# A change to a kernel

A Trainium2 kernel in Tile for eight cores. Each change is traced through the code before it is run; then its result is given, and at the end why.

## The inputs

From the reference program:

~~~python
D_MODEL = 1024
BATCH = 1
SEQ = 2048
DEPTH = 1
CHUNK = 64
RMS_EPS = 1e-6
GDN_HEADS = 8
GDN_DK = 128
GDN_DV = 128
GDN_CONV = 4
SWA_HEADS = 16
SWA_KV_HEADS = 2
SWA_HEAD_DIM = 64
SWA_WINDOW = 128
SWA_BAND_CHUNKS = SWA_WINDOW // CHUNK
REL_BUCKETS = 32
REL_MAX_DIST = 128
GDN_QK_W = GDN_HEADS * GDN_DK
GDN_V_W = GDN_HEADS * GDN_DV
GDN_CONV_CH = 2 * GDN_QK_W + GDN_V_W
SWA_Q_W = SWA_HEADS * SWA_HEAD_DIM
SWA_KV_W = SWA_KV_HEADS * SWA_HEAD_DIM
IN_SPLITS = (GDN_QK_W, GDN_QK_W, GDN_V_W, GDN_HEADS, GDN_HEADS, GDN_V_W,
             SWA_Q_W, SWA_KV_W, SWA_KV_W, SWA_Q_W, D_MODEL, D_MODEL)
D_IN = sum(IN_SPLITS)
SPLIT_POINTS = tuple(int(v) for v in np.cumsum(IN_SPLITS)[:-1])
kernel_name = "hybrid_gdn_swa_sink_gated_merge"
_drawn_inputs = setup_float32
def setup_float32(seed: int = 0) -> dict:
    key = jax.random.key(0)
    ks = jax.random.split(key, 14)
    f32 = jnp.float32
    nrm = jax.random.normal
    x = nrm(ks[0], (BATCH, SEQ, D_MODEL), f32)
    norm_w = 1.0 + 0.02 * nrm(ks[1], (DEPTH, D_MODEL), f32)
    w_in = nrm(ks[2], (DEPTH, D_MODEL, D_IN), f32) * D_MODEL ** -0.5
    conv_w = nrm(ks[3], (DEPTH, GDN_CONV, GDN_CONV_CH), f32) * GDN_CONV ** -0.5
    a_log = jnp.log(jax.random.uniform(ks[4], (DEPTH, GDN_HEADS), f32, minval=1.0, maxval=16.0))
    dt = jnp.exp(jax.random.uniform(ks[5], (DEPTH, GDN_HEADS), f32,
                                    minval=math.log(1e-3), maxval=math.log(1e-1)))
    dt_bias = dt + jnp.log(-jnp.expm1(-dt))
    gdn_norm_w = 1.0 + 0.02 * nrm(ks[6], (DEPTH, GDN_DV), f32)
    attn_sinks = nrm(ks[7], (DEPTH, SWA_HEADS), f32)
    w_o_a = nrm(ks[8], (DEPTH, GDN_V_W, D_MODEL), f32) * GDN_V_W ** -0.5
    w_o_b = nrm(ks[9], (DEPTH, SWA_Q_W, D_MODEL), f32) * SWA_Q_W ** -0.5
    w_out = nrm(ks[10], (DEPTH, D_MODEL, D_MODEL), f32) * D_MODEL ** -0.5
    rel_bias = 0.5 * nrm(ks[11], (REL_BUCKETS, SWA_HEADS), f32)
    final_norm_w = 1.0 + 0.02 * nrm(ks[12], (D_MODEL,), f32)
    return {"x": x, "norm_w": norm_w, "w_in": w_in, "conv_w": conv_w, "a_log": a_log,
            "dt_bias": dt_bias, "gdn_norm_w": gdn_norm_w, "attn_sinks": attn_sinks,
            "w_o_a": w_o_a, "w_o_b": w_o_b, "w_out": w_out, "rel_bias": rel_bias,
            "final_norm_w": final_norm_w}
def setup_float32(seed=0):
    import zlib
    import numpy as np
    out = dict(_drawn_inputs(seed))
    spreads = {}
    factors = {'norm_w': 4.999, 'gdn_norm_w': 8.0, 'attn_sinks': 8.0, 'final_norm_w': 2.887}
    for name, (base, spread) in spreads.items():
        noise = np.random.default_rng([zlib.crc32(name.encode()), seed]).standard_normal(out[name].shape)
        drawn = base * np.exp(spread * noise) if base else spread * noise
        out[name] = __import__('jax').numpy.asarray(drawn.astype(out[name].dtype))
    for name, factor in factors.items():
        out[name] = (out[name] * factor).astype(out[name].dtype)
    return out
def setup_inputs():
    return {k: jnp.asarray(v).astype(jnp.bfloat16) for k, v in setup_float32(0).items()}
~~~

## The kernel

This version passes the check below.

~~~python
import math
from contextlib import ExitStack
import ml_dtypes
import numpy as np
import concourse.bass as bass
from concourse import mybir
BF = mybir.dt.bfloat16
F32 = mybir.dt.float32
AF = mybir.ActivationFunctionType
ALU = mybir.AluOpType
GROUPS = [list(range(8))]
def input_shard_spec():
    return {}
def _rel_onehot():
    r = np.arange(192)
    rel = r - 127
    nb, max_exact = 16, 8
    ret = (rel > 0).astype(np.int32) * nb
    n = np.abs(rel)
    large = max_exact + (
        np.log(np.maximum(n, 1) / max_exact) / math.log(128 / max_exact) * (nb - max_exact)
    ).astype(np.int32)
    large = np.minimum(large, nb - 1)
    bucket = ret + np.where(n < max_exact, n, large)
    oh = np.zeros((128, 192), np.float32)
    oh[bucket, r] = 8.0
    return oh
def _consts():
    i = np.arange(128)
    ident = np.eye(128)
    upper = (i[:, None] <= i[None, :]).astype(np.float32)
    slow = (i[:, None] > i[None, :]).astype(np.float32)
    ones = np.ones((128, 128))
    neg = np.where(i[:, None] > i[None, :], -30000.0, 0.0)
    strict = (i[:, None] < i[None, :]).astype(np.float32)
    bd = ((i[:, None] // 64) == (i[None, :] // 64)).astype(np.float32)
    st = np.zeros((128, 128))
    st[:, :64] = (strict * bd)[:, :64] + (strict * bd)[:, 64:]
    st[:, 64:] = np.eye(128)[:, :64] + np.eye(128)[:, 64:]
    return np.concatenate([ident, upper, slow, ones, neg, st, _rel_onehot()], 1).astype(
        ml_dtypes.bfloat16
    )
def kernel(tc, ins, outs):
    nc = tc.nc
    x, w_in = ins["x"][0], ins["w_in"][0]
    w_oa, w_ob, w_out = ins["w_o_a"][0], ins["w_o_b"][0], ins["w_out"][0]
    out = outs[0][0]
    V, S, G, T, SP = nc.vector, nc.scalar, nc.gpsimd, nc.tensor, nc.sync
    cdram = nc.inline_tensor(_consts(), name="kconst")
    cm = np.zeros((8, 128), np.float32)
    cm[0, :64] = -1e30
    mdram = nc.inline_tensor(cm.astype(ml_dtypes.bfloat16), name="kmask")
    with ExitStack() as st:
        pool = lambda name, bufs, **kw: st.enter_context(tc.tile_pool(name=name, bufs=bufs, **kw))
        one = pool("one", 1)
        big = pool("big", 2)
        two = pool("two", 2)
        sm = pool("sm", 3)
        wst = pool("wst", 3)
        scratch = ExitStack()
        g1, g2 = (scratch.enter_context(tc.tile_pool(name=n, bufs=b)) for n, b in (("g1", 1), ("g2", 2)))
        dr = pool("dr", 1, space=bass.MemoryType.DRAM)
        pp = pool("pp", 1, space=bass.MemoryType.PSUM)
        pg = pool("pg", 3, space=bass.MemoryType.PSUM)
        pc = pool("pc", 1, space=bass.MemoryType.PSUM)
        po = pool("po", 1, space=bass.MemoryType.PSUM)
        pl = pool("pl", 2, space=bass.MemoryType.PSUM)
        def loc(shape=(128, 512), dt=F32):
            return pl.tile(list(shape), dt, name="loc", tag="loc")
        def gps(shape=(128, 512), dt=F32):
            return pg.tile(list(shape), dt, name="gps", tag="gps")
        def wchunk(load, after=None):
            t = wst.tile([128, 8, 512], BF, name="wchunk", tag="wchunk")
            if after is not None:
                hold(t[0:1, 0, 0:1], after)
            load(t)
            return t
        def hold(ap, after):
            V.tensor_copy(ap, after)
        def cols(c0):
            return lambda t: SP.dma_start(out=t[:], in_=w_in[:, c0 : c0 + 512].rearrange("(k p) c -> p k c", p=128))
        pid = SP.partition_id()
        xs = [one.tile([128, 1024], BF, name=f"x{s}", tag=f"xb{s}") for s in range(2)]
        cst = one.tile([128, 6 * 128 + 192], BF, name="cst")
        nrow = one.tile([8, 128], BF, name="nrow")
        SP.dma_start(out=xs[0][:], in_=x[bass.ds(pid * 128, 128), :])
        SP.dma_start(out=cst[:, 0:128], in_=cdram[:, 0:128])
        SP.dma_start(out=nrow[:], in_=ins["norm_w"][0].rearrange("(k p) -> k p", p=128))
        SP.dma_start(out=xs[1][:], in_=x[bass.ds(pid * 128 + 1024, 128), :])
        rows = one.tile([12, 128], BF, name="rows")
        for i in range(3):
            SP.dma_start(out=rows[4 * i : 4 * i + 4, :], in_=ins["conv_w"][0][:, bass.ds(pid * 128 + 1024 * i, 128)])
        wba = one.tile([128, 8, 16], BF, name="wba")
        SP.dma_start(out=wba[:], in_=w_in[:, 3072:3088].rearrange("(k p) c -> p k c", p=128))
        wg = [wchunk(cols(7440))]
        ident, upper, slow, ones, neg, blk = (cst[:, 128 * i : 128 * (i + 1)] for i in range(6))
        onehot = cst[0:32, 768 : 768 + 192]
        strict64, ident64 = (a.unsqueeze(1).to_broadcast([128, 8, 64]) for a in (blk[:, 0:64], blk[:, 64:128]))
        b4 = lambda ap: ap.unsqueeze(1).to_broadcast([128, 4, 128])
        mhalf = one.tile([128, 16], F32, name="mhalf")
        G.memset(mhalf[:], -0.5)
        prow = gps((128, 8), BF)
        T.transpose(prow[:], nrow[:], ident[0:8, 0:8])
        ncol = one.tile([128, 8], F32, name="ncol")
        V.tensor_copy(ncol[:], prow[:])
        nwb = ncol[:].unsqueeze(2).to_broadcast([128, 8, 128])
        hx = one.tile([128, 2, 8, 192], BF, name="hx")
        mine = [one.tile([128, 8, 128], BF, name=f"mine{s}", tag=f"mo{s}") for s in range(2)]
        every = [big.tile([128, 8, 8, 128], BF, name="ev", tag="big") for s in range(2)]
        def norm_t(xt, psum=gps):
            junk = one.tile([128, 1024], BF, name="junk", tag="junk")
            ss = sm.tile([128, 1], F32, name="ss")
            S.activation(junk[:], xt[:], AF.Square, accum_out=ss[:])
            s1 = sm.tile([128, 1], F32, name="s1")
            V.tensor_scalar(s1[:], ss[:], 1.0 / 1024, 1e-6, ALU.mult, ALU.add)
            r = sm.tile([128, 1], F32, name="r")
            G.tensor_tensor(r[:], s1[:], mhalf[:, 0:1], ALU.pow)
            xn = two.tile([128, 1024], BF, name="xn", tag="xn")
            V.tensor_scalar(xn[:], xt[:], r[:], None, ALU.mult)
            ps = psum((128, 8, 128), BF)
            for k in range(8):
                T.transpose(ps[:, k, :], xn[:, 128 * k : 128 * k + 128], ident)
            return ps
        def gather(s):
            with tc.collective(replica_groups=GROUPS, shared_outs=[every[s][:]], sems=1, stream=f"ev{s}") as cc:
                inc = cc.remote_dma_broadcast_einops(
                    every[s][:], mine[s][:], remote_sem=cc.sems[0], repeat="R p k f -> S p R k f"
                )
                cc.wait_inc(cc.sems[0], inc, acquire=[every[s][:]])
        def load_whd(i):
            c0 = (0, 1024, 2048, 3088)[i]
            SP.dma_start(
                out=whd[:, :, i, :], in_=w_in[:, bass.ds(pid * 128 + c0, 128)].rearrange("(k p) c -> p k c", p=128)
            )
        whd = one.tile([128, 8, 4, 128], BF, name="whd")
        load_whd(1)
        load_whd(0)
        SP.dma_start(out=cst[:, 128:], in_=cdram[:, 128:])
        adt = one.tile([128, 2], BF, name="adt")
        SP.dma_start(out=adt[:, 0:1], in_=ins["a_log"][0][bass.ds(pid, 1)].partition_broadcast(128))
        SP.dma_start(out=adt[:, 1:2], in_=ins["dt_bias"][0][bass.ds(pid, 1)].partition_broadcast(128))
        gw = one.tile([128, 128], BF, name="gw")
        SP.dma_start(out=gw[:], in_=ins["gdn_norm_w"][0].partition_broadcast(128))
        rel = one.tile([32, 16], BF, name="rel")
        SP.dma_start(out=rel[:], in_=ins["rel_bias"][:, :])
        wkv = one.tile([128, 8, 256], BF, name="wkv", tag="o1")
        ba_s = one.tile([128, 8, 4], F32, name="ba_s")
        for s in range(2):
            ps = norm_t(xs[s])
            if s == 0:
                V.tensor_tensor(mine[0][:, 0:5], ps[:, 0:5], nwb[:, 0:5], ALU.mult)
                for k in range(5, 8):
                    S.activation(mine[0][:, k], ps[:, k], AF.Copy, scale=ncol[:, k : k + 1])
                gather(0)
                V.tensor_copy(hx[:, 0, :, 64:192], mine[0][:])
            else:
                V.tensor_tensor(hx[:, 1, :, 64:192], ps[:], nwb, ALU.mult)
            psb = pl.tile([128, 16], F32, name="psb", tag="loc")
            for k in range(8):
                T.matmul(psb[:], lhsT=hx[:, s, k, 64:192], rhs=wba[:, k, :], start=k == 0, stop=k == 7)
            V.tensor_copy(ba_s[:, :, 2 * s : 2 * s + 2], psb[:].rearrange("p (t h) -> p h t", t=2))
        hold(whd[0:1, 0, 2, 0:1], every[0][0:1, 0, 0, 0:1])
        load_whd(2)
        ba = one.tile([128, 8, 4], F32, name="ba")
        with tc.collective(replica_groups=GROUPS, shared_outs=[ba[:]], sems=1, stream="ba") as cc:
            inc = cc.remote_dma_broadcast_einops(ba[:], ba_s[:], remote_sem=cc.sems[0], rearrange="R p S f -> S p R f")
            cc.wait_inc(cc.sems[0], inc, acquire=[ba[:]])
        prow = gps((128, 12), BF)
        T.transpose(prow[:], rows[:], ident[0:12, 0:12])
        ccol = one.tile([128, 12], F32, name="ccol")
        V.tensor_copy(ccol[:], prow[:])
        gw2 = one.tile([128, 128], BF, name="gw2")
        V.tensor_scalar(gw2[:], gw[:], 0.5, None, ALU.mult)
        ea = one.tile([128, 2], F32, name="ea")
        S.activation(ea[:, 0:1], adt[:, 0:1], AF.Exp)
        V.tensor_copy(ea[:, 1:2], adt[:, 1:2])
        wq = []
        def second_gather():
            z0 = state["zp"][0:1, 1, 3:4]
            wq.append(wchunk(cols(4112), z0))
            hold(whd[0:1, 0, 3, 0:1], z0)
            load_whd(3)
            wq.append(wchunk(cols(4112 + 512), z0))
            hold(mine[1][0:1, 0, 0:1], state["zp"][0:1, 1, 3:4])
            V.tensor_copy(mine[1][:], hx[:, 1, :, 64:192])
            gather(1)
        def decays():
            bav = ba[:].rearrange("p r (s t) -> p t s r", t=2)
            beta = one.tile([128, 2, 8], F32, name="beta")
            S.activation(beta[:], bav[:, 0], AF.Tanh, scale=0.5)
            V.tensor_scalar(beta[:], beta[:], 0.5, 0.5, ALU.mult, ALU.add)
            av = one.tile([128, 16], F32, name="av")
            V.tensor_scalar(av[:].rearrange("p (s r) -> p s r", s=2), bav[:, 1], ea[:, 1:2], None, ALU.add)
            e1 = one.tile([128, 16], F32, name="e1")
            V.scalar_tensor_tensor(e1[:], av[:], -1.0, av[:], ALU.mult, ALU.min)
            S.activation(e1[:], e1[:], AF.Exp)
            S.activation(e1[:], e1[:], AF.Ln, bias=1.0)
            gg = one.tile([128, 16], F32, name="gg")
            V.scalar_tensor_tensor(gg[:], av[:], 0.0, e1[:], ALU.max, ALU.add)
            V.tensor_scalar(gg[:], gg[:], ea[:, 0:1], -1.0, ALU.mult, ALU.mult)
            ghl = one.tile([128, 2, 16], BF, name="ghl")
            V.tensor_copy(ghl[:, 0, :], gg[:])
            V.tensor_tensor(ghl[:, 1, :], gg[:], ghl[:, 0, :], ALU.subtract)
            ps = gps((128, 3, 16))
            for i, m in enumerate((upper, slow, ones)):
                T.matmul(ps[:, i, :], lhsT=m, rhs=ghl[:, 0, :], start=True, stop=False)
                T.matmul(ps[:, i, :], lhsT=m, rhs=ghl[:, 1, :], start=False, stop=True)
            egs = one.tile([128, 3, 16], F32, name="egs")
            S.activation(egs[:], ps[:], AF.Exp)
            return beta, ghl, egs
        att = {}
        def att_loads():
            after = state["zp"][0:1, 1, 3:4]
            def t_(shape, name, **kw):
                t = one.tile(shape, BF, name=name, **kw)
                hold(t[0:1, 0:1], after)
                return t
            xh = t_([128, 1024], "xh", tag="o0")
            SP.dma_start(out=xh[0:64, :], in_=x[bass.ds(((pid * 2 + 31) % 32) * 64, 64), :])
            hold(xh[64:65, 0:1], state["zp"][64:65, 1, 3:4])
            SP.dma_start(out=xh[64:128, :], in_=x[bass.ds(pid * 128 + 960, 64), :])
            hold(wkv[0:1, 0, 0:1], after)
            SP.dma_start(out=wkv[:], in_=w_in[:, 5136:5392].rearrange("(k p) c -> p k c", p=128))
            snk = t_([128, 8], "snk")
            sk2 = ins["attn_sinks"][0].rearrange("(b par) -> par b", par=2)
            with nc.allow_non_contiguous_dma(reason="16 sink values"):
                for par in range(2):
                    SP.dma_start(out=snk[64 * par : 64 * par + 64, :], in_=sk2[par].partition_broadcast(64))
            mrow = t_([128, 128], "mrow")
            SP.dma_start(out=mrow[:], in_=mdram[bass.ds(pid, 1), :].squeeze(0).partition_broadcast(128))
            ps = gps((16, 192))
            T.matmul(ps[:], lhsT=rel[:], rhs=onehot, start=True, stop=True)
            rb = one.tile([16, 192], BF, name="rb")
            hold(rb[0:1, 0:1], after)
            V.tensor_copy(rb[:], ps[:])
            bdram = dr.tile([16, 64, 192], BF, name="bdram")
            SP.dma_start(out=bdram[:], in_=rb[:].unsqueeze(1).to_broadcast([16, 64, 192]))
            bias = one.tile([128, 8, 128], BF, name="bias", tag="xb0")
            full = bdram[:]
            for par in range(2):
                src = bass.AP(full.tensor, full.offset + par * 64 * 192 + 63, [[191, 64], [2 * 64 * 192, 8], [1, 128]])
                SP.dma_start(out=bias[64 * par : 64 * par + 64], in_=src)
            bias0 = one.tile([128, 8, 128], BF, name="bias0", tag="xb1")
            G.tensor_tensor(bias0[:], bias[:], mrow[:].unsqueeze(1).to_broadcast([128, 8, 128]), ALU.add)
            fw = t_([128, 1024], "fw")
            SP.dma_start(out=fw[:], in_=ins["final_norm_w"][:].partition_broadcast(128))
            att.update(xh=xh, snk=snk, fw=fw, bias=bias, bias0=bias0)
        def att_setup():
            ps = norm_t(att["xh"], loc)
            for s in range(2):
                V.tensor_tensor(hx[:, s, :, 0:64], ps[:, :, 64 * s : 64 * s + 64], nwb[:, :, 0:64], ALU.mult)
            snf = one.tile([128, 8], F32, name="snf")
            V.tensor_copy(snf[:], att["snk"][:])
            att.update(snf=snf)
        osend = [one.tile([128, 8, 128], BF, name=f"osend{s}") for s in range(2)]
        state = {"bf": None, "f": None, "zp": None}
        grp = [{}, {}]
        tF = one.tile([128, 8, 128], BF, name="tF")
        G.memset(tF[:], 0.0)
        h64 = (slice(0, 64), slice(64, 128))
        def gdn_proj(s, half):
            ev = every[s]
            zp = g2.tile([128, 3, 515], BF, name="zp")
            if state["zp"] is None:
                G.memset(zp[:, :, 0:3], 0.0)
            else:
                G.tensor_copy(zp[:, :, 0:3], state["zp"][:, :, 512:515])
            if half == 0:
                grp[s]["qkv"] = g2.tile([128, 3, 1024], BF, name="qkv")
            qkv = grp[s]["qkv"]
            ts = slice(512 * half, 512 * half + 512)
            for i in (1, 0, 2):
                ps = gps((128, 4, 128)) if s == 0 else pp.tile([128, 4, 128], F32, name="gproj", tag="gproj")
                for k in range(8):
                    T.matmul(
                        ps[:], lhsT=whd[:, k, i, :], rhs=ev[:, 4 * half : 4 * half + 4, k, :], start=k == 0, stop=k == 7
                    )
                S.copy(zp[:, i, 3:515], ps[:].rearrange("p a b -> p (a b)"))
                acc = g2.tile([128, 512], F32, name="acc")
                S.activation(acc[:], ps[:].rearrange("p a b -> p (a b)"), AF.Copy, scale=ccol[:, 4 * i + 3 : 4 * i + 4])
                for k in range(3):
                    w = ccol[:, 4 * i + k : 4 * i + k + 1]
                    V.scalar_tensor_tensor(acc[:], zp[:, i, k : k + 512], w, acc[:], ALU.mult, ALU.add)
                th = g1.tile([128, 512], F32, name="th", tag="th")
                S.activation(th[:], acc[:], AF.Tanh, scale=0.5)
                V.scalar_tensor_tensor(qkv[:, i, ts], th[:], 1.0, acc[:], ALU.add, ALU.mult)
            state["zp"] = zp
        def gdn_gate(s):
            ev = every[s]
            zg = g1.tile([128, 8, 128], BF, name="zg")
            for half in range(2):
                psz = pp.tile([128, 4, 128], F32, name="gproj", tag="gproj")
                for p in range(4):
                    for k in range(8):
                        T.matmul(psz[:, p], lhsT=ev[:, 4 * half + p, k, :], rhs=whd[:, k, 3, :], start=k == 0, stop=k == 7)
                th = g1.tile([128, 4, 128], F32, name="thz", tag="th")
                S.activation(th[:], psz[:], AF.Tanh, scale=0.5)
                zt = g1.tile([128, 4, 128], BF, name="zt")
                V.scalar_tensor_tensor(zt[:], th[:], 1.0, psz[:], ALU.add, ALU.mult)
                G.tensor_tensor(zg[:, 4 * half : 4 * half + 4], zt[:], b4(gw2[:]), ALU.mult)
            grp[s]["zg"] = zg
        def gdn_decay(s):
            dec = g1.tile([128, 8, 128], BF, name="dec")
            egb = g1.tile([128, 8, 128], BF, name="egb")
            for half in range(2):
                cs = slice(4 * half, 4 * half + 4)
                gcol = slice(8 * s + 4 * half, 8 * s + 4 * half + 4)
                gu = g1.tile([128, 2, 4, 128], BF, name="gu", tag="gs")
                for i in range(2):
                    G.tensor_tensor(gu[:, i], b4(upper), ghl[:, i, gcol].unsqueeze(2).to_broadcast([128, 4, 128]), ALU.mult)
                pe = gps((128, 4, 128))
                T.matmul(pe[:], lhsT=slow, rhs=gu[:, 0], start=True, stop=False)
                T.matmul(pe[:], lhsT=slow, rhs=gu[:, 1], start=False, stop=False)
                T.matmul(pe[:], lhsT=ident, rhs=b4(neg), start=False, stop=True)
                S.activation(dec[:, cs], pe[:], AF.Exp)
                pe2 = gps((128, 4, 128))
                T.matmul(pe2[:], lhsT=ones, rhs=gu[:, 0], start=True, stop=False)
                T.matmul(pe2[:], lhsT=ones, rhs=gu[:, 1], start=False, stop=True)
                S.activation(egb[:, cs], pe2[:], AF.Exp)
            grp[s].update(dec=dec, egb=egb)
        def gdn_intra(s):
            gcol = slice(8 * s, 8 * s + 8)
            qkv, dec, egb = grp[s]["qkv"], grp[s]["dec"], grp[s]["egb"]
            tok = lambda i, c: qkv[:, i, 128 * c : 128 * c + 128]
            def norms(i):
                sq = g1.tile([128, 1024], BF, name="sq", tag="gs")
                (V if i == 1 else G).tensor_tensor(sq[:], qkv[:, i, :], qkv[:, i, :], ALU.mult)
                pss = gps((128, 8))
                for p in range(8):
                    T.matmul(pss[:, p : p + 1], lhsT=sq[:, 128 * p : 128 * p + 128], rhs=ones[:, 0:1], start=True, stop=True)
                return pss
            sse = sm.tile([128, 8], F32, name="sse")
            V.tensor_scalar(sse[:], norms(1)[:], 4e-6, None, ALU.add)
            rk = g2.tile([128, 8], F32, name="rk")
            G.tensor_tensor(rk[:], sse[:], mhalf[:, 0:8], ALU.pow)
            wsc = sm.tile([128, 8], F32, name="wsc")
            V.tensor_tensor(wsc[:], beta[:, s, :], rk[:], ALU.mult)
            bneg = sm.tile([128, 8], F32, name="bneg")
            V.scalar_tensor_tensor(bneg[:], wsc[:], -1.0, rk[:], ALU.mult, ALU.mult)
            kq = g2.tile([128, 8, 2, 128], BF, name="kq")
            mt = g1.tile([128, 8, 128], BF, name="mt")
            kqr = g1.tile([128, 8, 128], BF, name="kqr", tag="kr")
            for hh in range(4):
                ps = gps((128, 2, 2, 128))
                for p in range(2):
                    c = 2 * hh + p
                    T.matmul(
                        ps[:, p],
                        lhsT=tok(1, c),
                        rhs=qkv[:, 0:2, 128 * c : 128 * c + 128],
                        start=True,
                        stop=True,
                    )
                for p in range(2):
                    c = 2 * hh + p
                    V.scalar_tensor_tensor(mt[:, c, :], ps[:, p, 1, :], bneg[:, c : c + 1], dec[:, c, :], ALU.mult, ALU.mult)
                for p in range(2):
                    c = 2 * hh + p
                    S.activation(kqr[:, c, :], ps[:, p, 0, :], AF.Copy, scale=rk[:, c : c + 1])
            G.tensor_tensor(kq[:, :, 1, :], kqr[:], dec[:], ALU.mult)
            xsc = sm.tile([128, 8, 2], F32, name="xsc")
            V.tensor_scalar(xsc[:, :, 0], egs[:, 0, gcol], -1.0, None, ALU.mult)
            V.tensor_tensor(xsc[:, :, 1], sse[:], rk[:], ALU.mult)
            ckd = sm.tile([128, 8], F32, name="ckd")
            V.tensor_tensor(ckd[:], rk[:], egs[:, 1, gcol], ALU.mult)
            qg = g1.tile([128, 8, 128], BF, name="qg", tag="kr")
            G.tensor_tensor(qg[:], qkv[:, 0, :].rearrange("p (c t) -> p c t", c=8), egb[:], ALU.mult)
            cq = g2.tile([128, 8], F32, name="cq")
            V.tensor_scalar(cq[:], norms(0)[:], 5.12e-4, 4e-6 * 5.12e-4, ALU.mult, ALU.add)
            X = g1.tile([128, 8, 2, 128], BF, name="X")
            def natural(hh):
                cs = slice(4 * hh, 4 * hh + 4)
                pt = gps((128, 4, 2, 128), BF)
                for p in range(4):
                    for i in range(2):
                        T.transpose(pt[:, p, i, :], tok(1 + i, 4 * hh + p), ident)
                V.tensor_tensor(
                    X[:, cs].rearrange("p a b c -> p (a b) c"),
                    pt[:].rearrange("p a b c -> p (a b) c"),
                    xsc[:, cs].rearrange("p a b -> p (a b)").unsqueeze(2).to_broadcast([128, 8, 128]),
                    ALU.mult,
                )
                for p in range(4):
                    c = 4 * hh + p
                    S.activation(kq[:, c, 0, :], pt[:, p, 0, :], AF.Copy, scale=ckd[:, c : c + 1])
            def blocks(ps, lhs, rhs):
                for p in range(8):
                    for h in range(2):
                        T.matmul(ps[h64[h], p], lhsT=lhs[h64[h], p], rhs=rhs[h64[h], p], start=True, stop=True)
            pT = g2.tile([128, 8, 64], BF, name="pT", tag="pT")
            for h in range(2):
                V.tensor_tensor(pT[h64[h]], mt[h64[h], :, h64[h]], strict64[h64[h]], ALU.mult)
            tT = g2.tile([128, 8, 64], BF, name="tT", tag="tT")
            V.tensor_tensor(tT[:], pT[:], ident64, ALU.add)
            ps = gps((128, 8, 64), BF)
            for p in range(8):
                for h in range(2):
                    T.transpose(ps[h64[h], p], pT[h64[h], p], ident[h64[h], h64[h]])
            pN = g2.tile([128, 8, 64], BF, name="pN", tag="pN")
            S.copy(pN[:], ps[:])
            for lev in range(1, 6):
                if lev in (2, 3):
                    natural(lev - 2)
                ps = gps((128, 8, 64))
                blocks(ps, pT, pN)
                pN2 = g2.tile([128, 8, 64], BF, name="pN", tag="pN")
                S.copy(pN2[:], ps[:])
                if lev < 5:
                    ps = gps((128, 8, 64))
                    blocks(ps, pN, pT)
                    pT2 = g2.tile([128, 8, 64], BF, name="pT", tag="pT")
                    S.copy(pT2[:], ps[:])
                ps = gps((128, 8, 64))
                blocks(ps, pN2, tT)
                if lev < 5:
                    tT2 = g2.tile([128, 8, 64], BF, name="tT", tag="tT")
                    V.tensor_tensor(tT2[:], ps[:], tT[:], ALU.add)
                    pN, pT, tT = pN2, pT2, tT2
                else:
                    for h in range(2):
                        V.tensor_tensor(tF[h64[h], :, h64[h]], ps[h64[h]], tT[h64[h]], ALU.add)
            ps = gps((64, 8, 64), BF)
            for p in range(8):
                T.transpose(ps[:, p], tF[0:64, p, 0:64], ident[0:64, 0:64])
            tN = g1.tile([64, 8, 64], BF, name="tN")
            S.copy(tN[:], ps[:])
            ps = gps((128, 8, 64))
            for p in range(8):
                T.matmul(ps[64:128, p], lhsT=mt[0:64, p, 64:128], rhs=tN[:, p], start=True, stop=True)
            yt = g1.tile([128, 8, 64], BF, name="yt")
            S.copy(yt[64:128], ps[64:128])
            ps = gps((64, 8, 64))
            for p in range(8):
                T.matmul(ps[:, p], lhsT=yt[64:128, p], rhs=tF[64:128, p, 64:128], start=True, stop=True)
            V.tensor_copy(tF[0:64, :, 64:128], ps[:])
            wu = g1.tile([128, 8, 2, 128], BF, name="wu")
            aT = g1.tile([128, 8, 128], BF, name="aT")
            rT = g1.tile([128, 8, 128], BF, name="rT")
            for hh in range(4):
                ps = gps((128, 2, 2, 128))
                for p in range(2):
                    T.matmul(ps[:, p], lhsT=tF[:, 2 * hh + p], rhs=X[:, 2 * hh + p], start=True, stop=True)
                c = 2 * hh
                S.activation(wu[:, c], ps[:, 0], AF.Copy, scale=wsc[:, c : c + 1])
                V.tensor_scalar(wu[:, c + 1], ps[:, 1], wsc[:, c + 1 : c + 2], None, ALU.mult)
                ps = gps((128, 2, 2, 128))
                for p in range(2):
                    c = 2 * hh + p
                    T.matmul(ps[:, p], lhsT=wu[:, c, 0], rhs=kq[:, c], start=True, stop=True)
                cs = slice(2 * hh, 2 * hh + 2)
                S.copy(aT[:, cs], ps[:, :, 0, :])
                V.tensor_tensor(rT[:, cs], ps[:, :, 1, :], qg[:, cs], ALU.add)
            grp[s].update(kq=kq, wu=wu, aT=aT, rT=rT, cq=cq)
        def gdn_scan(s):
            kq, wu, aT, rT, cq, zg = (grp[s][n] for n in ("kq", "wu", "aT", "rT", "cq", "zg"))
            for p in range(8):
                c = 8 * s + p
                sbf, sf = state["bf"], state["f"]
                if p % 4 == 0:
                    pso = po.tile([128, 4, 128], F32, name="pso")
                    so = sm.tile([128, 4], F32, name="so")
                if c < 15:
                    psc = pc.tile([128, 128], F32, name="psc")
                    T.matmul(psc[:], lhsT=kq[:, p, 0], rhs=wu[:, p, 1], start=True, stop=c == 0)
                    nbf = sm.tile([128, 128], BF, name="sbf")
                    nf = sm.tile([128, 128], F32, name="sf")
                    if c == 0:
                        V.tensor_copy(nbf[:], psc[:])
                        V.tensor_copy(nf[:], psc[:])
                    else:
                        T.matmul(psc[:], lhsT=aT[:, p], rhs=sbf[:], start=False, stop=True)
                        V.scalar_tensor_tensor(nbf[:], sf[:], egs[:, 2, c : c + 1], psc[:], ALU.mult, ALU.add)
                        V.scalar_tensor_tensor(nf[:], sf[:], egs[:, 2, c : c + 1], psc[:], ALU.mult, ALU.add)
                    state["bf"], state["f"] = nbf, nf
                q = p % 4
                T.matmul(pso[:, q], lhsT=kq[:, p, 1], rhs=wu[:, p, 1], start=True, stop=c == 0)
                if c > 0:
                    T.matmul(pso[:, q], lhsT=rT[:, p], rhs=sbf[:], start=False, stop=True)
                jo = sm.tile([128, 128], BF, name="jo")
                S.activation(jo[:], pso[:, q], AF.Square, accum_out=so[:, q : q + 1])
                if q < 3:
                    continue
                cs = slice(p - 3, p + 1)
                s1 = sm.tile([128, 4], F32, name="so1")
                V.scalar_tensor_tensor(s1[:], so[:], 1.0 / 128, cq[:, cs], ALU.mult, ALU.add)
                ro = sm.tile([128, 4], F32, name="ro")
                G.tensor_tensor(ro[:], s1[:], mhalf[:, 0:4], ALU.pow)
                oa = g1.tile([128, 4, 128], BF, name="oa")
                for q in range(4):
                    V.scalar_tensor_tensor(oa[:, q], pso[:, q], ro[:, q : q + 1], zg[:, p - 3 + q, :], ALU.mult, ALU.mult)
                for q in range(4):
                    T.matmul(pso[:, q], lhsT=oa[:, q], rhs=ident, start=True, stop=True)
                S.copy(osend[s][:, cs, :], pso[:])
        def local_block(lhs):
            ps = loc((128, 2, 128))
            for k in range(8):
                T.matmul(ps[:], lhsT=lhs(k), rhs=hx[:, :, k, 64:192], start=k == 0, stop=k == 7)
            return ps
        qT = one.tile([128, 8, 256], BF, name="qT", tag="qtb")
        szb = one.tile([128, 8, 256], BF, name="szb")
        tg = [one.tile([128, 8, 256], BF, name=f"tg{i}") for i in range(2)]
        kT = one.tile([128, 2, 2, 192], BF, name="kT")
        vw = one.tile([128, 4, 128], BF, name="vw")
        def proj_kv():
            ps = loc((128, 2, 192))
            for k in range(8):
                T.matmul(ps[:], lhsT=wkv[:, k, 0:128], rhs=hx[:, :, k, :], start=k == 0, stop=k == 7)
            for kv in range(2):
                pr = slice(64 * kv, 64 * kv + 64)
                with tc.high_priority():
                    S.copy(kT[pr, kv], ps[pr])
                SP.dma_start(out=kT[64 - 64 * kv : 128 - 64 * kv, kv], in_=kT[pr, kv])
            ps = loc((128, 4, 128))
            for s in range(2):
                for n in range(2):
                    for k in range(8):
                        T.matmul(
                            ps[:, 2 * s + n],
                            lhsT=hx[:, s, k, 64 * n : 64 * n + 128],
                            rhs=wkv[:, k, 128:256],
                            start=k == 0,
                            stop=k == 7,
                        )
            with tc.high_priority():
                S.copy(vw[:], ps[:])
        def proj_q():
            for c in range(2):
                wt = wq[c]
                for j in range(4):
                    ps = local_block(lambda k: wt[:, k, 128 * j : 128 * j + 128])
                    with tc.high_priority():
                        S.copy(qT[:, 4 * c + j, :], ps[:].rearrange("p a b -> p (a b)"))
        def proj_zb(c):
            if True:
                wt = wchunk(cols(5392 + 512 * c))
                for j in range(4):
                    ps = local_block(lambda k: wt[:, k, 128 * j : 128 * j + 128])
                    th = two.tile([128, 2, 128], F32, name="thb", tag="thb")
                    with tc.high_priority():
                        S.activation(th[:], ps[:], AF.Tanh, scale=0.5)
                    with tc.high_priority():
                        V.scalar_tensor_tensor(
                            szb[:, 4 * c + j, :].rearrange("p (a b) -> p a b", a=2), th[:], 1.0, ps[:], ALU.add, ALU.mult
                        )
        def proj_gate(i, c, wt=None):
            if wt is None:
                wt = wchunk(cols(6416 + 1024 * i + 512 * c))
            for j in range(4):
                ps = local_block(lambda k: wt[:, k, 128 * j : 128 * j + 128])
                with tc.high_priority():
                    S.activation(tg[i][:, 4 * c + j, :], ps[:].rearrange("p a b -> p (a b)"), AF.Tanh, scale=0.5)
        obT = szb
        ppT = {}
        def swa_probs(s, n):
            bias, bias0, snf = att["bias"], att["bias0"], att["snf"]
            lg = one.tile([128, 8, 128], F32, name="lg", tag="lgy")
            mx = sm.tile([128, 8], F32, name="mx")
            bs = bias0 if s == 0 and n == 0 else bias
            for hh in range(2):
                ps = loc((128, 4, 128))
                for bb in range(4):
                    b = 4 * hh + bb
                    for par in range(2):
                        pr = slice(64 * par, 64 * par + 64)
                        T.matmul(
                            ps[pr, bb, :],
                            lhsT=qT[pr, b, 128 * s + 64 * n : 128 * s + 64 * n + 64],
                            rhs=kT[pr, hh, s, 64 * n : 64 * n + 128],
                            start=True,
                            stop=True,
                        )
                for bb in range(4):
                    b = 4 * hh + bb
                    with tc.high_priority():
                        V.tensor_tensor_reduce(
                            lg[:, b, :], ps[:, bb, :], bs[:, b, :], 0.125, snf[:, b : b + 1], ALU.add, ALU.max, mx[:, b : b + 1]
                        )
            nm = sm.tile([128, 8], F32, name="nm")
            with tc.high_priority():
                V.tensor_scalar(nm[:], mx[:], -1.0, None, ALU.mult)
            sd = sm.tile([128, 8], F32, name="sd")
            with tc.high_priority():
                V.tensor_tensor(sd[:], snf[:], mx[:], ALU.subtract)
            with tc.high_priority():
                S.activation(sd[:], sd[:], AF.Exp)
            pr_ = one.tile([128, 8, 128], BF, name="pr", tag="junk")
            su = sm.tile([128, 8], F32, name="su")
            for b in range(8):
                with tc.high_priority():
                    S.activation(pr_[:, b, :], lg[:, b, :], AF.Exp, bias=nm[:, b : b + 1], accum_out=su[:, b : b + 1])
            with tc.high_priority():
                V.tensor_tensor(su[:], su[:], sd[:], ALU.add)
            with tc.high_priority():
                V.tensor_scalar(su[:], su[:], 2.0, None, ALU.mult)
            with tc.high_priority():
                V.reciprocal(su[:], su[:])
            pn = two.tile([128, 8, 128], BF, name="pn", tag="pn")
            ppT[s, n] = pn
            G.tensor_tensor(pn[:], pr_[:], su[:].unsqueeze(2).to_broadcast([128, 8, 128]), ALU.mult)
        def swa_out(s, n):
            pn = ppT[s, n]
            ps = loc((128, 8, 128), BF)
            for b in range(8):
                T.transpose(ps[:, b, :], pn[:, b, :], ident)
            t = one.tile([128, 8, 2, 64], BF, name="ppT")
            with tc.high_priority():
                S.copy(t[:].rearrange("p a b c -> p a (b c)"), ps[:])
            ps = loc((128, 8, 64))
            for kv in range(2):
                for par in range(2):
                    T.matmul(
                        ps[64 * par : 64 * par + 64, 4 * kv : 4 * kv + 4],
                        lhsT=vw[:, 2 * s + n, 64 * kv : 64 * kv + 64],
                        rhs=t[:, 4 * kv : 4 * kv + 4, par, :],
                        start=True,
                        stop=True,
                    )
            ts = slice(128 * s + 64 * n, 128 * s + 64 * n + 64)
            with tc.high_priority():
                V.tensor_tensor(obT[:, :, ts], ps[:], szb[:, :, ts], ALU.mult)
        tb = one.tile([128, 8, 256], BF, name="tb", tag="qtb")
        wob = []
        def yb(s):
            if not wob:
                wob.extend(
                    wchunk(lambda t: SP.dma_start(
                        out=t[:], in_=w_ob[:, 512 * c : 512 * c + 512].rearrange("(k p) c -> p k c", p=128)))
                    for c in range(2)
                )
            ts = slice(128 * s, 128 * s + 128)
            for c in range(2):
                ps = loc((128, 4, 128))
                for j in range(4):
                    for k in range(8):
                        T.matmul(
                            ps[:, j], lhsT=wob[c][:, k, 128 * j : 128 * j + 128], rhs=obT[:, k, ts], start=k == 0, stop=k == 7
                        )
                cs = slice(4 * c, 4 * c + 4)
                with tc.high_priority():
                    V.scalar_tensor_tensor(tb[:, cs, ts], tg[1][:, cs, ts], 1.0, ps[:], ALU.add, ALU.mult)
        def exchange(s):
            orc = one.tile([128, 8, 128], BF, name=f"orc{s}", tag=f"mo{s}")
            with tc.collective(replica_groups=GROUPS, shared_outs=[orc[:]], sems=1, stream=f"o{s}") as cc:
                inc = cc.remote_dma_broadcast_einops(orc[:], osend[s][:], remote_sem=cc.sems[0], rearrange="R p S f -> S p R f")
                cc.wait_inc(cc.sems[0], inc, acquire=[orc[:]])
            return orc
        fin = {}
        def final(s, orc):
            if not fin:
                for n, w in (("a", w_oa), ("o", w_out)):
                    t = big.tile([128, 8, 1024], BF, name=f"wf{n}", tag="big")
                    SP.dma_start(out=t[:], in_=w.rearrange("(k p) c -> p k c", p=128))
                    fin[n] = [t[:, :, 0:512], t[:, :, 512:1024]]
            mg = two.tile([128, 8, 128], BF, name="mg", tag="pn")
            for c in range(2):
                ps = loc((128, 4, 128))
                for j in range(4):
                    for k in range(8):
                        T.matmul(
                            ps[:, j], lhsT=fin["a"][c][:, k, 128 * j : 128 * j + 128], rhs=orc[:, k, :], start=k == 0, stop=k == 7
                        )
                m1 = two.tile([128, 4, 128], BF, name="m1", tag="thb")
                cs = slice(4 * c, 4 * c + 4)
                ts = slice(128 * s, 128 * s + 128)
                V.scalar_tensor_tensor(m1[:], tg[0][:, cs, ts], 1.0, ps[:], ALU.add, ALU.mult)
                V.tensor_tensor(mg[:, cs, :], m1[:], tb[:, cs, ts], ALU.add)
            xr = two.tile([128, 1024], BF, name="xr", tag="xn")
            SP.dma_start(out=xr[:], in_=x[bass.ds(pid * 128 + 1024 * s, 128), :])
            y = one.tile([128, 1024], F32, name="y", tag="lgy")
            for c in range(2):
                ps = loc()
                for k in range(8):
                    T.matmul(ps[:], lhsT=mg[:, k, :], rhs=fin["o"][c][:, k, :], start=k == 0, stop=k == 7)
                V.scalar_tensor_tensor(
                    y[:, 512 * c : 512 * c + 512], ps[:], 0.5, xr[:, 512 * c : 512 * c + 512], ALU.mult, ALU.add
                )
            junk = one.tile([128, 1024], BF, name="junk", tag="junk")
            ss = sm.tile([128, 1], F32, name="ss")
            S.activation(junk[:], y[:], AF.Square, accum_out=ss[:])
            s1 = sm.tile([128, 1], F32, name="s1")
            V.tensor_scalar(s1[:], ss[:], 1.0 / 1024, 1e-6, ALU.mult, ALU.add)
            r = sm.tile([128, 1], F32, name="r")
            G.tensor_tensor(r[:], s1[:], mhalf[:, 0:1], ALU.pow)
            o = one.tile([128, 1024], BF, name=f"o{s}", tag=f"o{s}")
            V.scalar_tensor_tensor(o[:], y[:], r[:], att["fw"][:], ALU.mult, ALU.mult)
            ga = gap.tile([128, 8, 1024], BF, name="ga")
            with tc.collective(replica_groups=GROUPS, shared_outs=[ga[:]], sems=1, stream="fin") as cc:
                inc = cc.remote_dma_broadcast_einops(ga[:], o[:], remote_sem=cc.sems[0], repeat="R p f -> S p R f")
                cc.wait_inc(cc.sems[0], inc, acquire=[ga[:]])
            SP.dma_start(out=out[1024 * s : 1024 * s + 1024, :].rearrange("(r p) f -> p r f", p=128), in_=ga[:])
        proj_gate(1, 0, wg[0])
        beta, ghl, egs = decays()
        gdn_proj(0, 0)
        second_gather()
        att_loads()
        gdn_decay(0)
        gdn_proj(0, 1)
        gdn_intra(0)
        gdn_proj(1, 0)
        gdn_proj(1, 1)
        gdn_gate(0)
        gdn_scan(0)
        o0 = exchange(0)
        gdn_decay(1)
        gdn_intra(1)
        gdn_gate(1)
        gdn_scan(1)
        o1 = exchange(1)
        with tc.high_priority():
            att_setup()
        proj_q()
        proj_kv()
        swa_probs(0, 0)
        proj_zb(0)
        swa_probs(0, 1)
        proj_zb(1)
        swa_out(0, 0)
        swa_probs(1, 0)
        proj_gate(0, 0)
        swa_out(0, 1)
        swa_probs(1, 1)
        proj_gate(0, 1)
        swa_out(1, 0)
        proj_gate(1, 1)
        swa_out(1, 1)
        yb(0)
        scratch.close()
        gap = pool("gap", 2)
        final(0, o0)
        yb(1)
        final(1, o1)
~~~

## The check

Each version is built for the chip and then run in the instruction-level simulator with its race detector on. The run must end, and the outputs must be finite and agree with the reference within bounds. A version can fail by a data race, a semaphore race, a deadlock, NaN or inf, wrong values, a read of memory that it has not written, or a refusal by the build. The simulator fills memory that was never written with NaN and refuses most reads of bytes that still belong to an earlier tile. Tile gives a tile its slot at its first write; tiles of one tag take their slots in the order in which the code first writes them, while other ready work may be reordered; a deadlock over slots is found when the kernel is built.

## Change 1, to the kernel above

~~~diff
--- before.py
+++ after.py
@@ -4,6 +4,7 @@
 import numpy as np
 import concourse.bass as bass
 from concourse import mybir
+from concourse.libnrt import PhysicalAddress, get_dma_mask_from_physical, logical_to_physical_core_id
 BF = mybir.dt.bfloat16
 F32 = mybir.dt.float32
 AF = mybir.ActivationFunctionType
@@ -683,14 +684,32 @@
             G.tensor_tensor(r[:], s1[:], mhalf[:, 0:1], ALU.pow)
             o = one.tile([128, 1024], BF, name=f"o{s}", tag=f"o{s}")
             V.scalar_tensor_tensor(o[:], y[:], r[:], att["fw"][:], ALU.mult, ALU.mult)
-            ga = gap.tile([128, 8, 1024], BF, name="ga")
-            with tc.collective(replica_groups=GROUPS, shared_outs=[ga[:]], sems=1, stream="fin") as cc:
-                inc = cc.remote_dma_broadcast_einops(ga[:], o[:], remote_sem=cc.sems[0], repeat="R p f -> S p R f")
-                cc.wait_inc(cc.sems[0], inc, acquire=[ga[:]])
-            SP.dma_start(out=out[1024 * s : 1024 * s + 1024, :].rearrange("(r p) f -> p r f", p=128), in_=ga[:])
-        proj_gate(1, 0, wg[0])
+            ga = gap.tile([128, 7, 1024], BF, name="ga")
+            to_core0(o, ga, f"fin{s}")
+            rows_out = out[1024 * s : 1024 * s + 1024, :]
+            SP.dma_start(out=rows_out[0:128, :], in_=o[:])
+            SP.dma_start(out=rows_out[128:1024, :].rearrange("(r p) f -> p r f", p=128), in_=ga[:])
+        def to_core0(o, ga, stream):
+            with tc.collective(replica_groups=GROUPS, shared_outs=[ga[:]], sems=1, stream=stream) as cc:
+                for arm in tc.SwitchCoreId([mybir.EngineType.Pool]):
+                    r = arm.logical % 8
+                    phys = lambda k: logical_to_physical_core_id(arm.logical - r + k, arm.node_id_4, trn_type="TRN2")
+                    mask = lambda k: get_dma_mask_from_physical(phys(k), phys(0))
+                    if r == 0:
+                        cc.wait_entry_barrier(synchronizes=[ga[:]])
+                        cc.wait_inc(cc.sems[0], sum(bin(mask(k)).count("1") for k in range(1, 8)), acquire=[ga[:]])
+                    else:
+                        dst = PhysicalAddress.from_phys(phys(0), node_id=arm.node_id_4)
+                        cc.remote_dma(
+                            ga[:, r - 1, :],
+                            o[:],
+                            remote_sem=cc.sems[0],
+                            pid=dst.pnc,
+                            routing_id=dst.rid,
+                            dma_engine_mask=mask(r),
+                        )
+        gdn_proj(0, 0)
         beta, ghl, egs = decays()
-        gdn_proj(0, 0)
         second_gather()
         att_loads()
         gdn_decay(0)
~~~

### Trace

**Step 1. The diff, hunk by hunk.**
- Hunk 1 imports `PhysicalAddress`, `get_dma_mask_from_physical` and `logical_to_physical_core_id`.
- Hunk 2a, in `final`: `ga` shrinks from `[128, 8, 1024]` to `[128, 7, 1024]` in pool `gap`. The broadcast is replaced by `to_core0(o, ga, f"fin{s}")`, and one output DMA becomes two, from `o` and from `ga`.
- Hunk 2b adds `to_core0`: a collective with one semaphore, a `SwitchCoreId` on Pool, a wait for r = 0 and a `remote_dma` for r = 1..7.
- Hunk 2c, the call list: `proj_gate(1, 0, wg[0])` is deleted, and `gdn_proj(0, 0)` goes ahead of `decays()`. These touch `tg[1]`, `wg[0]`, and the tags `loc`, `gps` and `wchunk`.

**Step 2. Row arithmetic of the new output.**
For s = 0 on core 0, `rows_out[0:128, :]` takes the core's own `o`, which covers x rows `pid * 128 + 0`, that is 0..127. Sender r writes `ga[:, r - 1, :]`. The rearrange `"(r p) f -> p r f"` over `rows_out[128:1024]` puts slot 0 at rows 128..255 (r = 1), slot 3 at 512..639 (r = 4) and slot 6 at 896..1023 (r = 7). For s = 1 the base is 1024. Core 0 gets the right rows, and seven slots match seven senders. The tile is 14336 bytes per partition against 16384 before, so space only falls.

**Step 3. Increments and wait.**
Core 0 waits for `sum(bin(mask(k)).count("1") for k in range(1, 8))`, and sender r uses `dma_engine_mask=mask(r)`. Both come from the same lambda with `phys(k)` and `phys(0)`, so if each engine in a mask posts one increment, the total is the wait's value and no smaller set of sends can reach it. The Trainium skill's DMA page says each participating engine's last descriptor is a strongly ordered +1, which fits. Whether a remote DMA counts exactly so in this builder is not printed. Each `final` uses its own stream, `fin0` or `fin1`.

**Step 4. Does a sender know that core 0's `ga` is free?**
Only the r = 0 arm calls `cc.wait_entry_barrier(synchronizes=[ga[:]])`. How the senders are held until core 0 is ready lies in the collective's builder and is not in the printed lines. This stays open, without a finding.

**Step 5. What do cores 1..7 read from `ga`?**
The line `SP.dma_start(out=rows_out[128:1024, :]..., in_=ga[:])` stands outside the switch, so every core runs it. On core 3 nothing writes its local `ga`: its arm sends `o` to core 0's slot 2, and no peer targets core 3. The pool `gap` opens after `scratch.close()`, so those bytes may be old `g1`/`g2` bytes or unwritten ones. That is a read of bytes never written under this tile's name on seven cores. Whether the check objects depends on whether it follows every core. It is a suspicion that does not close, and it comes late in the program.

**Step 6. `gdn_proj(0, 0)` before `decays()`.**
`gdn_proj` reads `every[0]`, `whd` with i = 1, 0, 2, `ccol`, `state` and `grp`. Slices 1 and 0 are loaded early, slice 2 by `load_whd(2)` above the calls, and `ccol` is filled before. `state`, `grp` and `g2` are defined above. It names none of `beta`, `ghl` and `egs`. The first users of those are `gdn_decay(0)` (`ghl`) and `gdn_intra(0)` (`beta`, `egs`), both after `decays()`. The `gps` tag sees three `gdn_proj` tiles and then the `decays` tile instead of the reverse; each is drained by ScalarE reads that wait on nothing later. The move closes.

**Step 7. `wg[0]` with no reader.**
`wg = [wchunk(cols(7440))]` still takes the first of three `wchunk` slots. Then `second_gather` takes the other two, `wq[0]` and `wq[1]`. The fourth, in `proj_zb(0)`, needs the slot of `wg[0]`, whose only accessor is now its own load. The release depends on that load alone, so no cycle forms. `proj_zb(1)` needs `wq[0]`, read by `proj_q` earlier. No deadlock here.

**Step 8. Who writes `tg[1][:, 0:4, :]` now?**
The only writer of `tg` is `S.activation(tg[i][:, 4 * c + j, :], ...)` in `proj_gate`. The remaining calls are `proj_gate(0, 0)`, `proj_gate(0, 1)` and `proj_gate(1, 1)`.
- (0, 0) writes `tg[0]`, indices 0..3.
- (0, 1) writes `tg[0]`, indices 4..7.
- (1, 1) writes `tg[1]`, indices 4..7.
The deleted `proj_gate(1, 0, wg[0])` wrote `tg[1]`, indices 0..3. Is it re-added elsewhere? The second hunk's counts, 14 old and 32 new lines, agree with the lines printed, and neither hunk holds another `proj_gate`. The rest of the call list has no (1, 0). Those four blocks have no writer.

**Step 9. Who reads them?**
`yb(0)`, c = 0: `cs = slice(0, 4)`, `ts = slice(0, 128)`, and `V.scalar_tensor_tensor(tb[:, cs, ts], tg[1][:, cs, ts], 1.0, ps[:], ALU.add, ALU.mult)`. This reads `tg[1][:, 0:4, 0:128]`, which is 4 × 128 bf16 per partition that nothing wrote. The c = 1 trip reads 4..7, which are written. `yb(1)`, c = 0, reads 0..3 again, columns 128..255.
Does another tile's data lie there? `tg1` has its own name in pool `one` with a single slot, and no other tile shares that tag. The tile gets its slot at `proj_gate(1, 1)`'s first write, so the tile exists when `yb(0)` reads it, but half of it is still the NaN fill. Were the read let through, NaN + 1 times `ps` gives NaN in `tb[:, 0:4]`, then in `mg`, in `y` and in every output column through the `w_out` matmul.

**Step 10. Weighing.**
The missing `proj_gate(1, 0)` is certain on every core and every schedule, and it is met in `yb(0)`, ahead of `final(0)` and the `ga` reads of step 5. The open points in the collective come later, unless the builder objects to them. The forecast is a read of never-written memory in `tg[1]`. The nearest alternative is the same fault reported as NaN downstream.

Verdict before the run: it reads memory that it has not written, or goes out of bounds (chance of passing: 3 in 100).

### Result

The version read memory that it had not written, or went out of bounds.

~~~text
concourse.bass_interp.WorkerFailure: Worker process crashed during simulation: 1 (exit code 1), 2 (exit code 1), 3 (exit code 1), 4 (exit code 1), 5 (exit code 1), 6 (exit code 1), 7 (exit code 1), 8 (exit code 1)
Worker 1 raised RuntimeError: Attempt to read data for sbuf tensor tg1_265 (id: 46) accessed memory that's uninitialized
(The other workers' errors are in this exception's `raised`, and on stderr.)
~~~

## Why change 1 failed

Another version passed the same check. Against the failing version:

~~~diff
--- before.py
+++ after.py
@@ -684,7 +684,7 @@
             G.tensor_tensor(r[:], s1[:], mhalf[:, 0:1], ALU.pow)
             o = one.tile([128, 1024], BF, name=f"o{s}", tag=f"o{s}")
             V.scalar_tensor_tensor(o[:], y[:], r[:], att["fw"][:], ALU.mult, ALU.mult)
-            ga = gap.tile([128, 7, 1024], BF, name="ga")
+            ga = gas[s]
             to_core0(o, ga, f"fin{s}")
             rows_out = out[1024 * s : 1024 * s + 1024, :]
             SP.dma_start(out=rows_out[0:128, :], in_=o[:])
@@ -708,6 +708,7 @@
                             routing_id=dst.rid,
                             dma_engine_mask=mask(r),
                         )
+        proj_gate(1, 0, wg[0])
         gdn_proj(0, 0)
         beta, ghl, egs = decays()
         second_gather()
@@ -744,7 +745,10 @@
         swa_out(1, 1)
         yb(0)
         scratch.close()
-        gap = pool("gap", 2)
+        gap = pool("gap", 1)
+        gas = [gap.tile([128, 7, 1024], BF, name=f"ga{s}") for s in range(2)]
+        for ga in gas:
+            V.memset(ga[:], 0.0)
         final(0, o0)
         yb(1)
         final(1, o1)
~~~

The change deletes `proj_gate(1, 0, wg[0])`. The `S.activation(tg[i][:, 4 * c + j, :], ...)` in `proj_gate` is the only writer of `tg`. The calls left, (0, 0), (0, 1) and (1, 1), fill all of `tg[0]` but only blocks 4 to 7 of `tg[1]`. `tg[1]` gets its slot at the (1, 1) write, so blocks 0 to 3 still hold never-written bytes.

`yb(0)` then runs its c = 0 trip with `cs = slice(0, 4)` and reads `tg[1][:, cs, ts]`. The message names exactly that tensor, `tg1_265`, as "uninitialized". All eight listed workers crash, as a fault common to every core would make them.

In the earlier passing kernel the deleted call stood before `decays()` and filled those blocks. The repair puts `proj_gate(1, 0, wg[0])` back, before `gdn_proj(0, 0)`. That is a cure: the gate values are computed again.

The deciding rule is in the check and the message: a read of unwritten SBUF memory by an instruction such as this `V.scalar_tensor_tensor` is refused. A chip would be harmed too, since the code never computes half of the second gate and leftover SBUF bytes would scale the attention branch (not run).

The trace in hindsight. Steps 8 and 9 decided it: they listed the calls left, found `tg[1]` blocks 0 to 3 without a writer, and found their reader in `yb(0)`. 

Step 5's suspicion, the local `ga` read on cores 1 to 7 without any writer, lies after `yb(0)` and does not appear in the printed error, so the failing run leaves it open. The passing version removes it: `gas` is filled by `V.memset(ga[:], 0.0)` before `final(0, o0)`. There the zeros only give those bytes a value; on cores 1 to 7 they go to the output rows.

Steps 3 and 4 rested on unprinted parts of the builder: the count per remote DMA and how senders are held. The failing run settles neither. The later pass, with `to_core0` kept, settles them for the simulator only.

To carry over. When a change deletes or moves a call that fills one index range of a shared tile, list the calls that remain by index and compare them with every range that later code reads.
